# A change to a kernel

A Trainium2 kernel in Tile. Each change is traced through the code before it is run; then its result is given, and at the end why.

## The inputs

From the reference program:

~~~python
D_MODEL = 1024
BATCH = 1
SEQ = 256
DEPTH = 1
HEAD_DIM = 64
ATTN_GROUPS = ((128, 1), (512, 4), (2048, 16))
N_GROUPS = len(ATTN_GROUPS)
ATTN_HEADS_PER_GROUP = 4
ATTN_GROUP_WIDTH = ATTN_HEADS_PER_GROUP * HEAD_DIM
Q_BLOCK = 128
ROPE_THETA = 10000.0
RWKV_HEADS = 8
RWKV_WIDTH = RWKV_HEADS * HEAD_DIM
DECAY_LORA = 32
ICLR_LORA = 32
GATE_LORA = 96
RWKV_GN_EPS = 64e-5
D_FF = 4 * D_MODEL
PLE_DIM = 256
NORM_EPS = 1e-6
ATTN_QKV_COLS = 3 * N_GROUPS * ATTN_GROUP_WIDTH
RWKV_SPLITS = (RWKV_WIDTH, 2 * RWKV_WIDTH, 3 * RWKV_WIDTH,
               3 * RWKV_WIDTH + DECAY_LORA, 3 * RWKV_WIDTH + DECAY_LORA + ICLR_LORA)
RWKV_COLS = 3 * RWKV_WIDTH + DECAY_LORA + ICLR_LORA + GATE_LORA
GATE_COLS = 2 * D_MODEL
IN_COLS = ATTN_QKV_COLS + RWKV_COLS + GATE_COLS
SB_HEADS = 4
DSA_HEADS = 4
NSA_HEADS = 4
BRANCH_WIDTH = 4 * HEAD_DIM
IDX_HEADS = 4
IDX_DIM = 64
DSA_TOPK = 256
CMP_LEN = 32
CMP_STRIDE = 16
CMP_HIDDEN = 128
SEL_LEN = 64
SEL_TOPN = 16
WINDOW = 512
def setup_inputs(seed=0):
    out = dict(first_inputs(seed))
    for name, value in second_inputs(seed + 1).items():
        if name != "x":
            out[name + "_2"] = value
    return out
def setup_inputs(seed=0):
    import zlib
    import numpy as np
    out = dict(_drawn_inputs(seed))
    spreads = {}
    factors = {'rwkv_k_k': 6.16,
     'rwkv_k_a': 3.393,
     'rwkv_ln_w': 3.925,
     'rwkv_ln_b': 4.059,
     'mix_post_norm': 3.843,
     'ffn_pre_norm': 4.05,
     'ffn_post_norm': 4.598,
     'ple_post_norm': 4.829,
     'norm_mix_2': 3.307,
     'cmp_pos_k_2': 8.0,
     'cmp_w1_k_2': 3.588,
     'cmp_w2_k_2': 3.198,
     'cmp_pos_v_2': 6.583,
     'norm_mem_q_2': 8.0,
     'norm_mem_kv_2': 8.0,
     'norm_ffn_2': 2.813}
    for name, (base, spread) in spreads.items():
        noise = np.random.default_rng([zlib.crc32(name.encode()), seed]).standard_normal(out[name].shape)
        drawn = base * np.exp(spread * noise) if base else spread * noise
        out[name] = __import__('jax').numpy.asarray(drawn.astype(out[name].dtype))
    for name, factor in factors.items():
        out[name] = (out[name] * factor).astype(out[name].dtype)
    return out
~~~

## The kernel

This version passes the check below. Parts that the changes do not touch are left out, as marked.

~~~python
import math
from contextlib import ExitStack
import numpy as np
import concourse.bass as bass
import concourse.tile as tile
from concourse import mybir
from concourse._compat import with_exitstack
F32 = mybir.dt.float32
F32R = mybir.dt.float32r
I32 = mybir.dt.int32
AF = mybir.ActivationFunctionType
ALU = mybir.AluOpType
AX = mybir.AxisListType
PSUM = bass.MemoryType.PSUM
P = 128
S = 256
D = 1024
# ... lines 18 to 24 left out
_POFF = {}
# ... lines 26 to 44 left out
def _constants():
    c = np.zeros((P, NCST), np.float32)
    def put(name, a):
        a = np.asarray(a, np.float32).reshape(P, -1)
        c[:, _COFF[name]:_COFF[name] + a.shape[1]] = a
# ... lines 50 to 54 left out
    for window, dil in ((128, 1), (512, 4), (2048, 16)):
        groups.append((k <= q) & (q - k <= window) & ((q - k) % dil == 0))
    add = lambda ok: np.where(ok, 0.0, NEG)
    put("m0", np.concatenate([add(g[:P, :P]) for g in groups], 1))
    put("m1", np.concatenate([add(g[P:, :]) for g in groups], 1))
    put("caus", add(k <= q)[P:, :])
# ... lines 61 to 64 left out
    same = (i[:, None] // 64) == (i[None, :] // 64)
    put("tri2", np.concatenate([same & (i[:, None] <= i[None, :]), same & (i[:, None] < i[None, :])], 1))
    s64, t64 = np.arange(64)[:, None], np.arange(64)[None, :]
    half = np.concatenate([s64 <= t64, s64 < t64], 1)
    put("gtm", np.concatenate([half, half], 0))
# ... lines 70 to 87 left out
class Kern:
    def __init__(self, ctx, tc, I, out, dbg=None):
        self.ctx, self.tc, self.nc, self.I, self.out, self.dbg = ctx, tc, tc.nc, I, out, dbg or {}
# ... lines 91 to 109 stand in the diff
        t = pool.tile([P, n], F32, name="cst_" + which)
# ... lines 111 to 118 left out
    def dump(self, name, ap, dst=None):
        if name in self.dbg:
            d = self.dbg[name]
# ... lines 122 to 145 stand in the diff
        mm = self.nc.tensor.matmul
        h = xh[:, k, m * P:(m + 1) * P]
        l = xl[:, k, m * P:(m + 1) * P]
        mm(ps, h, w[0][:, cs:cs + cw], start=first, stop=False)
        mm(ps, h, w[1][:, cs:cs + cw], start=False, stop=False)
        mm(ps, l, w[0][:, cs:cs + cw], start=False, stop=last)
# ... lines 152 to 158 left out
    def lin_b(self, w, x, c0, cw, consume, nk=8):
        xh, xl = x
        ps = [self.pa.tile([P, 512], F32, name="accb", tag="acc")[:, :cw] for _ in range(2)]
        step = self.ksteps(nk, cw)
        for k0 in range(0, nk, step):
            ws = self.wload([(w[k0 * P:(k0 + step) * P, c0:c0 + cw], 0)], step, cw)
            for m in range(2):
                for k in range(step):
                    self.mm_b(ps[m], m, xh, xl, k0 + k, ws[k], 0, cw, k0 + k == 0, k0 + k == nk - 1)
        for m in range(2):
            consume(m, ps[m])
    def lin_a(self, w, x, pieces, consume, nk=8, starts=None):
        xh, xl = x
        cw = sum(n for _, n in pieces)
        starts = list(range(0, cw, P)) if starts is None else starts
        banks = [self.pa.tile([P, 2, 256], F32, name="acca", tag="acc") for _ in range((len(starts) + 1) // 2)]
        step = self.ksteps(nk, cw)
        for k0 in range(0, nk, step):
            srcs, o = [], 0
            for c0, n in pieces:
                srcs.append((w[k0 * P:(k0 + step) * P, c0:c0 + n], o))
                o += n
            ws = self.wload(srcs, step, cw)
            for i, cs in enumerate(starts):
                for k in range(step):
                    self.mm_a(banks[i // 2][:, i % 2, :], xh, xl, k0 + k, ws[k], cs, k0 + k == 0 and i % 2 == 0,
                              k0 + k == nk - 1 and (i % 2 == 1 or i == len(starts) - 1))
        for i in range(len(starts)):
            consume(i, banks[i // 2][:, i % 2, :])
    def rsqrt(self, ms, n, mul, add, floor=None):
        nc = self.nc
        v, h, t, y = (self.sm.tile([P, 8], F32, name=f"rs{i}", tag=f"rs{i}")[:, :n] for i in range(4))
        nc.vector.tensor_scalar(v, ms, float(mul), float(add), op0=ALU.mult, op1=ALU.add)
# ... lines 192 to 208 left out
    def row_rstd(self, srcs, n=D):
        nc = self.nc
        acc = self.sm.tile([P, 2], F32, name="ssq", tag="ssq")
# ... lines 212 to 217 left out
    def transposed(self, src, m, x, gain=None, nk=8):
        nc = self.nc
        xh, xl = x
        for k0 in range(0, nk, 4):
# ... lines 222 to 231 left out
    def norm_T(self, src, m, x, gain):
        nc = self.nc
        rstd = self.row_rstd([src])
        xn = self.jk.tile([P, 1024], F32, name="xn", tag="xn")
        nc.vector.tensor_scalar(xn, src, rstd, None, op0=ALU.mult)
        self.transposed(xn, m, x, gain)
    def xtile(self, pool, name, nk=8):
        return (pool.tile([P, nk, S], F32R, name=name + "h", tag=name + "h"),
                pool.tile([P, nk, S], F32R, name=name + "l", tag=name + "l"))
    def bcast(self, pool, name, n):
        t = pool.tile([P, n], F32, name="bc_" + name, tag="bc_" + name)
        ap = self.I[name]
        src = ap[0:1, :] if len(ap.shape) == 2 else ap.rearrange("(o n) -> o n", o=1)
        self.nc.gpsimd.dma_start(t, src.to_broadcast([P, n]))
        return t
    def softmax_rows(self, segs, dst, guard=False):
        nc = self.nc
        ns = len(segs)
        mx = self.sm.tile([P, 2], F32, name="mx", tag="mx")
        den = self.sm.tile([P, 1], F32, name="den", tag="den")
        o = 0
        for i, (ps, mask) in enumerate(segs):
            w = ps.shape[1]
            nc.vector.tensor_tensor_reduce(dst[:, o:o + w], ps, mask, -0.125, 3e38, ALU.add, ALU.min, mx[:, i:i + 1])
# ... lines 256 to 264 left out
    def rope(self, x, m, nh, ws, outs):
# ... lines 266 to 269 left out
        t1 = ws.tile([P, 8, 2, 32], F32, name="rp1", tag="rp1")[:, :nh]
        t2 = ws.tile([P, 8, 2, 32], F32, name="rp2", tag="rp2")[:, :nh]
# ... lines 272 to 276 left out
        for dst, h0 in outs:
            n = dst.shape[1]
            hs = slice(h0, h0 + n)
# ... lines 280 to 290 stand in the diff
                nc.tensor.matmul(ps[:, i, :w], q(2 * i + par), k(2 * i + par), start=True, stop=True)
            mx = self.sm.tile([P, 2], F32, name="mx2", tag="mx2")
            if mask is None:
                nc.vector.tensor_reduce(mx, ps, axis=AX.X, op=ALU.max)
                nc.vector.tensor_scalar(mx, mx, -0.125, None, op0=ALU.mult)
            for i in range(2):
                h = 2 * i + par
                if mask is None:
                    nc.scalar.activation(e[:, h, :w], ps[:, i, :w], AF.Exp, bias=mx[:, i:i + 1], scale=0.125, accum_out=den[:, h:h + 1])
# ... lines 300 to 306 stand in the diff
            for i in range(4):
                h, kt = (a + i) // nk, (a + i) % nk
                nc.tensor.transpose(tp[:, i, :], e[:, h, kt * P:(kt + 1) * P], self.ident)
            nc.scalar.copy(eT[:, a:a + 4, :], tp)
        ops = self.pw.tile([P, 4, 64], F32, name="o4", tag="w")
        for h in range(4):
            for kt in range(nk):
                nc.tensor.matmul(ops[:, h, :], eT[:, h * nk + kt, :], v(h, kt), start=kt == 0, stop=kt == nk - 1)
        nc.vector.reciprocal(den, den)
        return ops, den
    def rwkv_shift(self, pl, dst, ps, mu):
        nc = self.nc
        z = pl["a"].tile([P, 257], F32, name="z", tag="z", bufs=2)
        nc.gpsimd.memset(z[:, 0:1], 0.0)
        nc.scalar.copy(z[:, 1:257], ps)
        d = pl["a"].tile([P, 256], F32, name="zd", tag="zd")
        nc.vector.tensor_tensor(d, z[:, 0:256], z[:, 1:257], op=ALU.subtract)
        zz = z[:, 1:257]
        if len(dst.shape) == 3:
# ... lines 326 to 328 left out
    def rwkv_lora(self, pl, x):
# ... lines 330 to 333 left out
        A = pl["a"]
        one = pl["one"]
        lA = A.tile([P, S], F32, name="lA", tag="k")
        lB = one.tile([P, S], F32, name="lB")
        self.lin_a(W, x, [(base + 1536, 160)], lambda i, ps: shifted((lA, lB)[i], ps, self.p("mu", 12 + i)), starts=[0, 32])
        TW = A.tile([P, S], F32, name="TW", tag="tha")[0:64]
# ... lines 340 to 342 left out
        SG = A.tile([P, S], F32, name="SG", tag="r")
        nc.scalar.activation(SG, lB, AF.Tanh, scale=0.5)
        nc.vector.tensor_scalar(SG, SG, 0.5, 0.5, op0=ALU.mult, op1=ALU.add)
        wg = pl["b"].tile([P, 2, 512], F32, name="wg", tag="GT", bufs=2)
# ... lines 347 to 356 left out
        for m in range(2):
# ... lines 358 to 363 left out
            nc.scalar.copy(g[:, m, :], ps)
        hp = one.tile([P, 12], F32, name="hp")
        pa = self.par[:, _POFF["a0"]:_POFF["a0"] + 4]
        pk = self.par[:, _POFF["k_a"]:_POFF["k_a"] + 4]
        nc.vector.tensor_scalar(hp[:, 0:4], pa, 0.5, None, op0=ALU.mult)
# ... lines 369 to 371 left out
    def rwkv_pair(self, pl, q, j, st, x):
        nc = self.nc
        A = pl["a"]
        B = pl["b"]
        hp = q["hp"]
        k = A.tile([P, S], F32, name="k", tag="k")
        r = A.tile([P, S], F32, name="r", tag="r")
        rava = A.tile([P, 4, 4, 64], F32, name="rava", tag="rava", bufs=2)
        tha = A.tile([P, S], F32, name="tha", tag="tha")
        ps = self.pw.tile([P, S], F32, name="aps", tag="w")
        nc.tensor.matmul(ps, q["a2"][:, j * P:(j + 1) * P], q["lB"][0:32, :], start=True, stop=True)
        nc.scalar.activation(tha, ps, AF.Tanh, bias=hp[:, j:j + 1], scale=0.5)
# ... lines 384 to 390 stand in the diff
        rn = A.tile([P, S], F32, name="rn", tag="rn")
# ... lines 392 to 394 left out
        v4 = lambda t: t.rearrange("p (c t) -> p c t", t=64)
# ... lines 396 to 401 stand in the diff
        v2 = lambda t: t.rearrange("p (m t) -> p m t", t=P)
# ... lines 403 to 405 left out
        kk = A.tile([P, S], F32, name="kk", tag="kk")
        nc.vector.scalar_tensor_tensor(kk, k, self.p("k_k", j), rn, op0=ALU.mult, op1=ALU.mult)
        km = A.tile([P, S], F32, name="km", tag="km")
        nc.vector.tensor_scalar(km, tha, hp[:, 4 + j:5 + j], hp[:, 8 + j:9 + j], op0=ALU.mult, op1=ALU.add)
# ... lines 410 to 415 stand in the diff
        bkb = B.tile([P, 4, 3, 64], F32, name="bkb", tag="bkb")
        nc.vector.scalar_tensor_tensor(bkb[:, :, 0, :], v4(b2), 0.5, v4(Wi), op0=ALU.mult, op1=ALU.mult)
        nc.vector.tensor_tensor(bkb[:, :, 1, :], v4(km), v4(Wi), op=ALU.mult)
        nc.scalar.copy(bkb[:, :, 2, :], bkb[:, :, 0, :])
        wl = B.tile([P, 4], F32, name="wl", tag="wl4", bufs=2)
# ... lines 421 to 426 stand in the diff
        for m in range(2):
            nc.tensor.matmul(bps[:, m, :], rk[:, m * P:(m + 1) * P], self.c("bones2"), start=True, stop=True)
        nc.scalar.copy(st["bonus"][:, :, 2 * j:2 * j + 2], bps)
        vps = self.pw.tile([P, 2, P], F32, name="vps", tag="w")
        for m in range(2):
            vt = A.tile([P, P], F32, name="vt", tag="vt")
# ... lines 433 to 438 stand in the diff
            pr = slice(64 * e, 64 * e + 64)
# ... lines 440 to 443 left out
        AV = B.tile([P, 4, 2, 64], F32, name="AV", tag="AV", bufs=2)
        BK = B.tile([P, 4, 2, 64], F32, name="BK", tag="BK", bufs=2)
        for src, dst, o in ((rava, AV, 1), (bks.rearrange("p c (s t) -> p c s t", t=64), BK, 0)):
            for e in range(2):
                pr = slice(64 * e, 64 * e + 64)
                ps = self.pw.tile([P, 4, 64], F32, name="avps", tag="w")
# ... lines 450 to 455 stand in the diff
            nc.gpsimd.tensor_copy(Nf[pr], GT[pr, :, e, 64:128])
        bd = st["bd"][0]
        bcast64 = lambda n: self.c(n)[:, None, :].to_broadcast([P, 4, 64])
        def blockdiag(dst, src, mask=None):
            ps = self.pw.tile([64, 4, P], F32, name="bdps", tag="w")
            for c in range(4):
                nc.tensor.transpose(ps[:, c, :], src[:, c, :], self.ident)
            for e in range(2):
                pr = slice(64 * e, 64 * e + 64)
                nc.scalar.copy(dst[pr, :, pr], ps[:, :, pr])
# ... lines 466 to 472 left out
        NY = B.tile([P, 4, 2, 64], F32, name="NY", tag="NY", bufs=3)
# ... lines 474 to 477 left out
        NY2 = B.tile([P, 4, 2, 64], F32, name="NY", tag="NY", bufs=3)
# ... lines 479 to 484 stand in the diff
                n = B.tile([P, 4, 2, 64], F32, name="NY", tag="NY", bufs=3)
                nc.scalar.copy(n[:, :, 0, :], ps[:, :, 0:64])
                nc.vector.tensor_tensor(n[:, :, 1, :], NY2[:, :, 1, :], ps[:, :, 64:128], op=ALU.add)
                NY2 = n
            else:
                ps = mm4(BD, NY2[:, :, 1, :], 64)
# ... lines 491 to 504 stand in the diff
        ps = self.pw.tile([P, 4, 64], F32, name="x0ps", tag="w")
        for c in range(4):
            for e in range(2):
                me, ot = slice(64 * e, 64 * e + 64), slice(64 - 64 * e, 128 - 64 * e)
                nc.tensor.matmul(ps[me, c, :], GT[ot, c, e, 64:128], AV[ot, c, e, :], start=True, stop=True)
        nc.scalar.copy(X0, ps)
        ps = self.pw.tile([P, 4, 64], F32, name="abps", tag="w")
        for c in range(4):
            for e in range(2):
                me = slice(64 * e, 64 * e + 64)
                nc.tensor.matmul(ps[me, c, :], AV[me, c, e, :], Y[me, c, :], start=True, stop=True)
        nc.scalar.copy(AB, ps)
        ps = self.pw.tile([P, 4, 64], F32, name="u0ps", tag="w")
        for c in range(4):
            for e in range(2):
                me = slice(64 * e, 64 * e + 64)
                nc.tensor.matmul(ps[me, c, :], Y[me, c, :], X0[me, c, :], start=True, stop=True)
        nc.scalar.copy(U0, ps)
# ... lines 523 to 528 stand in the diff
            else:
                ps = self.pw.tile([P, 64], F32, name="ups", tag="w")
# ... lines 531 to 534 left out
            Sn = st["S"][j % 2][c % 2]
            if c < 3:
# ... lines 537 to 539 left out
                for e, me in enumerate(halves):
                    if Sp is None:
                        nc.vector.tensor_copy(Sn[me, e, :], ps[me, :])
                    else:
                        nc.vector.scalar_tensor_tensor(Sn[me, e, :], Sp[me, e, :], wl[me, c:c + 1], ps[me, :], op0=ALU.mult, op1=ALU.add)
            hs = halves[c % 2]
            yps = self.pw.tile([P, 2, 64], F32, name="yps", tag="w")
            if Sp is not None:
                nc.tensor.matmul(yps[hs].rearrange("p e v -> p (e v)"), rava[:, c, 0, :], Sp.rearrange("p e v -> p (e v)"), start=True, stop=False)
            for e in range(2):
                nc.tensor.matmul(yps[hs, e, :], GT[:, c, e, 0:64], AV[:, c, e, :], start=Sp is None, stop=Sp is None or e == 1)
            nc.scalar.copy(st["y"][hs, c // 2, 2 * j:2 * j + 2, :], yps[hs])
            Sp = Sn
    def rwkv_out(self, pl, q, st, x, gb):
        nc = self.nc
        T = pl["t"]
        for m in range(2):
            y = st["y"][:, m]
            b3 = lambda t: t[:, :, None].to_broadcast([P, 8, 64])
            s = self.sm.tile([P, 8], F32, name="gns", tag="gns")
            nc.vector.tensor_reduce(s, y, axis=AX.X, op=ALU.add)
            nc.vector.tensor_scalar(s, s, 1.0 / 64, None, op0=ALU.mult)
            yc = T.tile([P, 8, 64], F32, name="yc", tag="NY", bufs=3)
            nc.vector.tensor_tensor(yc, y, b3(s), op=ALU.subtract)
            sq = T.tile([P, 8, 64], F32, name="ysq", tag="NY", bufs=3)
            nc.scalar.activation(sq, yc, AF.Square)
            v = self.sm.tile([P, 8], F32, name="gnv", tag="gnv")
            nc.vector.tensor_reduce(v, sq, axis=AX.X, op=ALU.add)
# ... lines 568 to 572 left out
            bo = T.tile([P, 8, 64], F32, name="bo", tag="NY", bufs=3)
            nc.vector.tensor_tensor(bo, st["v"][:, m, :].rearrange("p (h d) -> p h d", d=64), b3(st["bonus"][:, m, :]), op=ALU.mult)
# ... lines 575 to 578 left out
    def dilated_project(self, A, x):
# ... lines 580 to 584 left out
        def qk(ci):
            def f(m, ps):
                t = A["t"].tile([P, 8, 64], F32, name="qkr", tag="qkr")
                self.rope(ps.rearrange("p (h d) -> p h d", d=64), m, 8, A["t"], [(t, 0)])
                tp = self.pw.tile([P, 4, P], F32, name="qktp", tag="w")
# ... lines 590 to 603 left out
    def dilated_attention(self, A, qkv, x):
        nc = self.nc
        qT, kT, v = qkv
        for m in range(2):
            w = P * (m + 1)
            o = A["t"].tile([P, 4, 64], F32, name="oat", tag="oat")
            for h in range(4):
# ... lines 611 to 613 left out
                mask = self.c("m1" if m else "m0")
# ... lines 615 to 629 left out
                eT = A["t"].tile([P, 6, P], F32, name="eT", tag="eT")
                for a in range(0, n, 4):
                    b = min(n, a + 4)
                    tp = self.pw.tile([P, 4, P], F32, name="etp", tag="w")
# ... lines 634 to 636 left out
                ops = self.pw.tile([P, 64], F32, name="ops", tag="w")
                for i in range(n):
                    g, kt = i // (m + 1), i % (m + 1)
# ... lines 640 to 653 left out
    def lin_b2(self, w, x, consume, nk=8):
        xh, xl = x
        ps = [[self.pa.tile([P, 512], F32, name="accw", tag="acc") for _ in range(2)] for _ in range(2)]
        step = 2
        for k0 in range(0, nk, step):
            ws = self.wload([(w[k0 * P:(k0 + step) * P, :], 0)], step, D)
# ... lines 660 to 665 left out
    def split_sb(self, src, h, l, scale=1.0):
        nc = self.nc
        nc.scalar.activation(h, src, AF.Copy, scale=scale)
        nc.vector.scalar_tensor_tensor(l, src, scale, h.bitcast(F32), op0=ALU.mult, op1=ALU.subtract)
    def gates(self, g, w, x, c0, n):
        for a in range(0, n, 512):
            self.lin_a(w, x, [(c0 + a, 512)],
                       lambda i, ps: self.nc.scalar.activation(g[:, a // P + i, :], ps, AF.Tanh, scale=0.5))
        return g
    def merge(self, pool, gate, ups, x):
# ... lines 676 to 678 left out
        for c4 in range(4):
            acc = None
            for b, (w, o, nk) in enumerate(ups):
                ws = self.wload([(w[:, c4 * 256:(c4 + 1) * 256], 0)], nk, 256)
                ps = self.pa.tile([P, 2, S], F32, name="up", tag="acc")
                for i in range(2):
                    for k in range(nk):
                        self.mm_a(ps[:, i, :], o[0], o[1], k, ws[k], i * P, k == 0, k == nk - 1)
                t = pool.tile([P, 2, S], F32, name="mg", tag="mg", bufs=3)
                nc.vector.scalar_tensor_tensor(t, gate[:, b * 8 + 2 * c4:b * 8 + 2 * c4 + 2, :], 1.0, ps, op0=ALU.add, op1=ALU.mult)
                if acc is not None:
                    nc.vector.tensor_tensor(t, t, acc, op=ALU.add)
                acc = t
            sl = slice(2 * c4, 2 * c4 + 2)
            self.split_sb(acc, xh[:, sl, :], xl[:, sl, :], 0.5)
    def ffn(self, x, w_in, w_out, nh, act, consume, width):
        ps = [[self.pa.tile([P, 512], F32, name="accf", tag="acc") for _ in range(2)] for _ in range(2)]
        nt = width // P
        def out(g, hh, hl):
            for t0 in range(0, nt, 2):
                k0 = g * nt + t0
                ws = self.wload([(w_out[k0 * P:(k0 + 2) * P, :], 0)], 2, D)
                for m in range(2):
                    for k in range(2):
                        for c in range(2):
                            self.mm_b(ps[m][c], m, hh, hl, t0 + k, ws[k], c * 512, 512, k0 + k == 0, k0 + k == nh // P - 1)
        with self.tc.tile_pool(name="hid", bufs=2) as hp:
            prev = None
            for g in range(nh // width):
                hh = hp.tile([P, nt, S], F32R, name="hh", tag="hh")
                hl = hp.tile([P, nt, S], F32R, name="hl", tag="hl")
                act(hp, x, w_in, g * width, nt, hh, hl)
                if prev is not None:
# ... lines 712 to 716 left out
    def act_relu2(self, hp, x, w, c0, nt, hh, hl):
# ... lines 718 to 727 stand in the diff
            nc.scalar.activation(r, ps, AF.Relu)
            q = hp.tile([P, 2, S], F32, name="rq", tag="rq")
            nc.vector.tensor_tensor(q, r, r, op=ALU.mult)
            sl = slice(2 * i, 2 * i + 2)
            nc.scalar.copy(hh[:, sl, :], q)
            nc.vector.tensor_tensor(hl[:, sl, :], q, hh[:, sl, :].bitcast(F32), op=ALU.subtract)
    def act_swiglu(self, hp, x, w, c0, nt, hh, hl):
        nc = self.nc
# ... lines 736 to 746 stand in the diff
            t = hp.tile([P, 2, S], F32, name="sw", tag="sw")
# ... lines 748 to 750 left out
            sl = slice(2 * i, 2 * i + 2)
            self.split_sb(t, hh[:, sl, :], hl[:, sl, :], 0.5)
    def block1(self):
        nc, tc, I, h = self.nc, self.tc, self.I, self.h
        mk = lambda es, name, bufs: es.enter_context(tc.tile_pool(name=name, bufs=bufs))
# ... lines 756 to 761 stand in the diff
                    nc.sync.dma_start(h[:, m, :], I["x"][m * P:(m + 1) * P, :])
                    self.norm_T(h[:, m, :], m, uT, "mix_pre_norm")
            oT = self.xtile(up, "oaT", 2)
            rT = self.xtile(up, "orT", 4)
            with ExitStack() as e2:
                pl = {"one": mk(e2, "rw1", 1), "a": mk(e2, "rwa", 1), "b": mk(e2, "rwb", 1)}
                self.consts(pl["one"], "rwkv")
                st = dict(
# ... lines 770 to 772 left out
                    S=[[pl["one"].tile([P, 2, 64], F32, name=f"S{a}{b}") for b in range(2)] for a in range(2)],
                    bd=[[pl["one"].tile([P, 4, P], F32, name=f"bd{a}{b}") for b in range(3)] for a in range(1)],
                )
                for t in st["bd"][0] + st["S"][0] + st["S"][1]:
                    nc.gpsimd.memset(t, 0.0)
# ... lines 778 to 796 stand in the diff
            self.lin_b2(I["w_out"], mT, lambda m, ps: self.post_norm_add(ps, m, gain, h))
            for m in range(2):
# ... lines 799 to 804 stand in the diff
                self.norm_T(h[:, m], m, fT, "ffn_pre_norm")
# ... lines 806 to 808 left out
            for m in range(2):
# ... lines 810 to 815 stand in the diff
            nc.scalar.dma_start(pin, I["p"].rearrange("(m p) d -> p m d", p=P))
            for m in range(2):
                self.transposed(pin[:, m], m, pT, nk=2)
            e0 = up.tile([P, 2, D], F32, name="e0")
            def half(m, ps):
                for c in range(2):
                    nc.scalar.mul(e0[:, m, c * 512:(c + 1) * 512], ps[c], 0.5)
            self.lin_b2(I["w_ple"], pT, half, nk=2)
# ... lines 824 to 827 left out
            def gated(m, ps):
                pieces = []
                for c in range(2):
                    cs = slice(c * 512, (c + 1) * 512)
                    t = self.jk.tile([P, 512], F32, name="pg", tag="pg", bufs=4)
                    nc.scalar.activation(t, ps[c], AF.Tanh, scale=0.5)
                    nc.vector.scalar_tensor_tensor(t, t, 1.0, e0[:, m, cs], op0=ALU.add, op1=ALU.mult)
                    pieces.append(t)
# ... lines 836 to 839 left out
    def columns2(self, pl, x):
        nc, I = self.nc, self.I
        W = I["w_in_2"]
        one, T = pl["one"], pl["t"]
        r = {}
        def t2(name, *shape):
            r[name] = one.tile([P, *shape], F32, name=name)
            return r[name]
        bT, aT, cT, dT = t2("bT", 4, S), t2("aT", 2, S), t2("cT", 3, S), t2("dT", 3, S)
# ... lines 849 to 851 left out
        def tr(t, dst, m, n):
            tp = self.pw.tile([P, 4, P], F32, name="ctp", tag="w")
            for i in range(n):
                nc.tensor.transpose(tp[:, i, :], t[:, 2 * i:2 * i + 2, :].rearrange("p h d -> p (h d)"), self.ident)
            nc.scalar.copy(dst[:, :, m * P:(m + 1) * P], tp[:, :n, :])
        def tile8():
            return T.tile([P, 8, 64], F32, name="rt", tag="rt", bufs=2)
# ... lines 859 to 893 left out
    def half(h):
        return slice(64 * (h % 2), 64 * (h % 2) + 64)
# ... lines 896 to 898 left out
        of = o.rearrange("p h d -> p (h d)")
        self.dump(name, of, lambda d: d[m * P:(m + 1) * P, :])
        self.transposed(of, m, x, nk=2)
    def dsa(self, pl, r, x):
        nc = self.nc
        T = pl["t"]
        for m in range(2):
            w = P * (m + 1)
            caus = self.causal(m)
# ... lines 908 to 927 left out
            ops, rd = self.attn4(T, m, w, lambda h: r["aT"][self.half(h), h // 2, qs], lambda h: r["bT"][self.half(h), 0, :w], sb,
# ... lines 929 to 932 left out
    def compress(self, pl, kT, which):
        nc, I = self.nc, self.I
        T = pl["t"]
# ... lines 936 to 939 left out
        for par in range(2):
            pr = self.half(par)
            src = kT[pr, :].rearrange("p (b i two) -> p two i b", i=8, two=2)[:, par]
# ... lines 943 to 957 left out
    def nsa(self, pl, r, x):
        nc, I = self.nc, self.I
        one, T = pl["one"], pl["t"]
# ... lines 961 to 963 left out
        w2v = T.tile([P, 64], F32, name="w2v", tag="w2v")
# ... lines 965 to 971 left out
        g = self.compress(pl, r["dT"][:, 0, :], "v")
# ... lines 973 to 975 left out
        for m in range(2):
            w = P * (m + 1)
            qs = slice(m * P, (m + 1) * P)
            caus = self.causal(m)
            q = lambda h: r["cT"][self.half(h), h // 2, qs]
            gate = r["gc"][:, m, :].rearrange("p (h j) -> p j h", j=3)
            e = T.tile([P, 4, 15], F32, name="ec", tag="ec")
            den = self.sm.tile([P, 4], F32, name="denc", tag="denc")
            mask = self.c("cmpm")[:, 15 * m:15 * m + 15]
            mx = self.sm.tile([P, 4], F32, name="mxc", tag="mxc")
            for par in range(2):
                ps = self.pw.tile([P, 2, 16], F32, name="cps2", tag="w")
                for i in range(2):
                    nc.tensor.matmul(ps[:, i, :15], q(2 * i + par), kc[self.half(par), :], start=True, stop=True)
                for i in range(2):
                    h = 2 * i + par
                    nc.vector.tensor_tensor_reduce(e[:, h, :], ps[:, i, :15], mask, -0.125, 3e38, ALU.add, ALU.min, mx[:, h:h + 1])
# ... lines 993 to 997 left out
            tp = self.pw.tile([15, 4, P], F32, name="ctp2", tag="w")
            for h in range(4):
                nc.tensor.transpose(tp[:, h, :], e[:, h, :], self.ident)
            eT = T.tile([15, 4, P], F32, name="ecT", tag="ecT")
            nc.scalar.copy(eT, tp)
            ops = self.pw.tile([P, 4, 64], F32, name="oc4", tag="w")
            for h in range(4):
                nc.tensor.matmul(ops[:, h, :], eT[:, h, :], vc, start=True, stop=True)
            o = T.tile([P, 4, 64], F32, name="oc", tag="oc", bufs=2)
            t = T.tile([P, 4, 64], F32, name="oct", tag="oct", bufs=2)
            b = lambda a: a[:, :, None].to_broadcast([P, 4, 64])
# ... lines 1009 to 1015 stand in the diff
            self.put_heads(o, m, x, "o_c")
    def stick(self, pl, r, x):
        nc = self.nc
        T = pl["t"]
        qk = r["qk"]
        z = T.tile([P, 4, 384], F32, name="sz", tag="sz")
        sp = T.tile([P, 4, 384], F32, name="ssp", tag="ssp")
        for h in range(4):
            pr = self.half(h)
# ... lines 1025 to 1033 left out
        for h in range(4):
# ... lines 1035 to 1037 left out
            nc.vector.tensor_tensor(z[:, h, :], z[:, h, :], ps, op=ALU.subtract)
        nc.scalar.activation(z, z, AF.Exp)
        for p2 in range(2):
            ps = self.pw.tile([P, S], F32, name="oaps", tag="w")
            for e in range(2):
                h = 2 * p2 + e
                pr = self.half(h)
                hs = slice(h * 64, h * 64 + 64)
# ... lines 1046 to 1048 left out
    def add_to_h(self, m, ps):
        for c in range(2):
            cs = slice(c * 512, (c + 1) * 512)
            self.nc.vector.tensor_tensor(self.h[:, m, cs], ps[c], self.h[:, m, cs], op=ALU.add)
    def block2(self):
        nc, tc, I, h = self.nc, self.tc, self.I, self.h
        mk = lambda es, name, bufs: es.enter_context(tc.tile_pool(name=name, bufs=bufs))
        dumph = lambda n: [self.dump(n, h[:, m], lambda d: d[m * P:(m + 1) * P, :]) for m in range(2)]
# ... lines 1057 to 1062 stand in the diff
                    self.norm_T(h[:, m], m, uT, "norm_mix_2")
            xa, xb, xc = (self.xtile(up, n, 2) for n in ("xa", "xb", "xc"))
            gt = up.tile([P, 24, S], F32, name="gate2")
            with ExitStack() as e2:
                pl = {"one": mk(e2, "m21", 1), "t": mk(e2, "m2t", 1)}
# ... lines 1068 to 1076 stand in the diff
            self.lin_b2(I["w_out_2"], mT, self.add_to_h)
# ... lines 1078 to 1083 stand in the diff
            for m in range(2):
# ... lines 1085 to 1090 left out
            self.lin_a(I["w_mem_kv_2"], memT, [(0, 256)], lambda i, ps: nc.scalar.copy(kT[:, i, :], ps))
            self.lin_b(I["w_mem_kv_2"], memT, 256, 256, lambda m, ps: nc.scalar.copy(vm[:, m, :], ps))
# ... lines 1093 to 1095 left out
            self.lin_a(I["w_mem_q_2"], hT, [(0, 256)], lambda i, ps: nc.scalar.copy(qT[:, i, :], ps))
            xo = self.xtile(up, "xo", 2)
            for m in range(2):
                qs = slice(m * P, (m + 1) * P)
                ops, rd = self.attn4(T, m, S, lambda hh: qT[self.half(hh), hh // 2, qs], lambda hh: kT[self.half(hh), hh // 2, :], None,
                                     lambda hh, kt: vm[:, kt, hh * 64:hh * 64 + 64])
                o = T.tile([P, 4, 64], F32, name="om", tag="om", bufs=2)
                nc.vector.tensor_tensor(o, ops, rd[:, :, None].to_broadcast([P, 4, 64]), op=ALU.mult)
                self.put_heads(o, m, xo, "o_mem")
            self.lin_b2(I["w_mem_o_2"], xo, self.add_to_h, nk=2)
# ... lines 1106 to 1111 stand in the diff
                self.norm_T(h[:, m], m, fT, "norm_ffn_2")
# ... lines 1113 to 1115 left out
            for m in range(2):
                rstd = self.row_rstd([h[:, m]])
                o = self.jk.tile([P, D], F32, name="fin", tag="fin", bufs=2)
# ... lines 1119 to 1121 left out
def tile_kernel(ctx, tc, I, out, dbg=None):
    I = dict(I)
    for n, a in I.items():
        while len(a.shape) > 2 and a.shape[0] == 1:
            a = a[0]
        I[n] = a
# ... lines 1128 to 1137 left out
def prepare(inputs):
    g = {k: np.ascontiguousarray(v) for k, v in inputs.items()}
    a = {n: g[n] for n in _DIRECT}
    par = np.zeros((P, NPAR), np.float32)
    def put(name, v):
        v = np.asarray(v).reshape(-1, P).T
        par[:, _POFF[name]:_POFF[name] + v.shape[1]] = v
# ... lines 1145 to 1160 left out
    I = {n: nc.dram_tensor(f"in_{n}_dram", a.shape, mybir.dt.from_np(a.dtype), kind="ExternalInput").ap() for n, a in arrays.items()}
# ... lines 1162 to 1166 left out
~~~

## The check

Each version is built for the chip and then run in the instruction-level simulator with its race detector on. The run must end, and the outputs must be finite and agree with the reference within bounds. A version can fail by a data race, a semaphore race, a deadlock, NaN or inf, wrong values, a read of memory that it has not written, or a refusal by the build. The simulator fills memory that was never written with NaN and refuses most reads of bytes that still belong to an earlier tile. Tile gives a tile its slot at its first write; tiles of one tag take their slots in the order in which the code first writes them, while other ready work may be reordered; a deadlock over slots is found when the kernel is built.

## Change 1, to the kernel above

~~~diff
--- before.py
+++ after.py
@@ -91,19 +91,27 @@
         nc = self.nc
         pool = lambda name, bufs, **k: ctx.enter_context(tc.tile_pool(name=name, bufs=bufs, **k))
         self.cp = pool("const", 1)
-        self.wr = pool("wraw", 2)
+        self.wr = pool("wraw", 4)
         self.wh = pool("wh", 4)
         self.wl = pool("wl", 4)
         self.sm = pool("small", 4)
+        self.sm0 = self.sm
+        self.sm1 = pool("small1", 2)
         self.hp = pool("resid", 1)
         self.h = self.hp.tile([P, 2, D], F32, name="h")
-        self.pa = pool("pacc", 4, space=PSUM)
-        self.pw = pool("pwork", 4, space=PSUM)
         self.cst = {}
         self.consts(self.cp, "all")
         self.par = self.cp.tile([P, NPAR], F32, name="par")
         nc.scalar.dma_start(self.par, I["par"])
         self.ident = self.c("ident")
+    def psum(self, es, acc, **streams):
+        tp = lambda n, b: es.enter_context(self.tc.tile_pool(name=n, bufs=b, space=PSUM))
+        self.pa = tp("pacc", acc)
+        self.streams = {n: (tp("pw_" + n, b), self.sm0 if n == "w" else self.sm1)
+                        for n, b in streams.items()}
+        self.stream(next(iter(streams)))
+    def stream(self, n):
+        self.pw, self.sm = self.streams[n]
     def consts(self, pool, which):
         o = _COFF[_CSETS[which][0][0]]
         n = sum(w for _, w in _CSETS[which])
@@ -122,24 +130,22 @@
             self.nc.gpsimd.dma_start(d if dst is None else dst(d), ap)
     def wload(self, srcs, kt, cols):
         nc = self.nc
-        n = kt * cols
-        raw = self.wr.tile([P, 2048], F32, name="wraw", tag="wraw")[:, :n].rearrange("p (k c) -> p k c", k=kt)
-        for src, off in srcs:
-            nc.sync.dma_start(raw[:, :, off:off + src.shape[1]], src.rearrange("(k p) c -> p k c", p=P))
-        step = kt // 2 if n > 1024 else kt
+        step = max(1, 1024 // cols)
         res = []
         for k0 in range(0, kt, step):
-            h = self.wh.tile([P, 1024], F32R, name="wh", tag="wh")[:, :step * cols].rearrange("p (k c) -> p k c", k=step)
-            l = self.wl.tile([P, 1024], F32R, name="wl", tag="wl")[:, :step * cols].rearrange("p (k c) -> p k c", k=step)
-            r = raw[:, k0:k0 + step, :]
-            nc.scalar.copy(h, r)
-            nc.vector.tensor_tensor(l, r, h.bitcast(F32), op=ALU.subtract)
-            res += [(h[:, k, :], l[:, k, :]) for k in range(step)]
+            n = min(step, kt - k0)
+            raw, h, l = (pool.tile([P, 1024], dt, name=nm, tag=nm)[:, :n * cols].rearrange("p (k c) -> p k c", k=n)
+                         for pool, dt, nm in ((self.wr, F32, "wraw"), (self.wh, F32R, "wh"), (self.wl, F32R, "wl")))
+            for src, off in srcs:
+                nc.sync.dma_start(raw[:, :, off:off + src.shape[1]], src[k0 * P:(k0 + n) * P, :].rearrange("(k p) c -> p k c", p=P))
+            nc.scalar.copy(h, raw)
+            nc.vector.tensor_tensor(l, raw, h.bitcast(F32), op=ALU.subtract)
+            res += [(h[:, k, :], l[:, k, :]) for k in range(n)]
         return res
     @staticmethod
     def ksteps(nk, cw):
-        step = max(1, min(nk, 2048 // cw))
-        while nk % step or (step * cw > 1024 and step % 2):
+        step = max(1, min(nk, 1024 // cw))
+        while nk % step:
             step -= 1
         return step
     def mm_b(self, ps, m, xh, xl, k, w, cs, cw, first, last):
@@ -280,11 +286,11 @@
             d = dst.rearrange("p h (two d) -> p h two d", two=2)
             nc.vector.tensor_tensor(d[:, :, 0, :], t1[:, hs, 0, :], t2[:, hs, 0, :], op=ALU.subtract)
             nc.vector.tensor_tensor(d[:, :, 1, :], t1[:, hs, 1, :], t2[:, hs, 1, :], op=ALU.add)
-    def attn4(self, ws, m, w, q, k, mask, v):
+    def attn4(self, ws, m, w, q, k, mask, v, t=""):
         nc = self.nc
         nk = w // P
         den = self.sm.tile([P, 4], F32, name="den4", tag="den4")
-        e = ws.tile([P, 4, S], F32, name="e4", tag="e4", bufs=2)
+        e = ws.tile([P, 4, S], F32, name="e4", tag="e4" + t)
         for par in range(2):
             ps = self.pw.tile([P, 2, S], F32, name="s4", tag="w")
             for i in range(2):
@@ -300,7 +306,7 @@
                 else:
                     nc.vector.tensor_tensor_reduce(e[:, h, :w], ps[:, i, :w], mask, -0.125, 3e38, ALU.add, ALU.min, mx[:, i:i + 1])
                     nc.scalar.activation(e[:, h, :w], e[:, h, :w], AF.Exp, bias=mx[:, i:i + 1], scale=-1.0, accum_out=den[:, h:h + 1])
-        eT = ws.tile([P, 8, P], F32, name="eT4", tag="eT4", bufs=2)
+        eT = ws.tile([P, 8, P], F32, name="eT4", tag="eT4" + t)
         n = 4 * nk
         for a in range(0, n, 4):
             tp = self.pw.tile([P, 4, P], F32, name="etp4", tag="w")
@@ -384,7 +390,7 @@
         dsts = (r, k, rava[:, :, 2, :])
         self.lin_a(self.I["w_in"], x, [(2304 + i * 512 + j * P, P) for i in range(3)],
                    lambda i, ps: self.rwkv_shift(pl, dsts[i], ps, self.p("mu", 4 * i + j)))
-        sq = A.tile([P, S], F32, name="sq", tag="sq")
+        sq = A.tile([P, S], F32, name="sq", tag="rk")
         nc.scalar.activation(sq, k, AF.Square, scale=self.p("k_k", j))
         ps = self.pw.tile([P, S], F32, name="ssps", tag="w")
         nc.tensor.matmul(ps, self.c("bones"), sq, start=True, stop=True)
@@ -396,6 +402,7 @@
         cps = self.pw.tile([P, 2, 256], F32, name="cps", tag="w")
         for m in range(2):
             nc.tensor.matmul(cps[:, m, :], q["lw"][:, m, j * P:(j + 1) * P], self.c("tri2"), start=True, stop=True)
+        yield
         Wc = A.tile([P, S], F32, name="Wc", tag="Wc")
         Wx = A.tile([P, S], F32, name="Wx", tag="Wx")
         Wi = A.tile([P, S], F32, name="Wi", tag="Wi")
@@ -410,6 +417,7 @@
         nc.vector.tensor_tensor(km, km, k, op=ALU.mult)
         b2 = A.tile([P, S], F32, name="b2", tag="b2")
         nc.vector.scalar_tensor_tensor(b2, tha, 1.0, kk, op0=ALU.add, op1=ALU.mult)
+        yield
         nc.vector.tensor_tensor(rava[:, :, 0, :], v4(r), v4(Wc), op=ALU.mult)
         nc.vector.scalar_tensor_tensor(rava[:, :, 1, :], v4(kk), -1.0, v4(Wx), op0=ALU.mult, op1=ALU.mult)
         nc.scalar.copy(rava[:, :, 3, :], rava[:, :, 1, :])
@@ -421,6 +429,7 @@
         nc.vector.tensor_copy(wl, v4(Wc)[:, :, 63])
         bks = B.tile([P, 4, 192], F32, name="bks", tag="bks")
         nc.vector.tensor_tensor(bks, bkb.rearrange("p c s t -> p c (s t)"), wl[:, :, None].to_broadcast([P, 4, 192]), op=ALU.mult)
+        yield
         rk = A.tile([P, S], F32, name="rk", tag="rk")
         nc.vector.scalar_tensor_tensor(rk, r, self.p("r_k", j), km, op0=ALU.mult, op1=ALU.mult)
         bps = self.pw.tile([P, 2, 2], F32, name="bps", tag="w")
@@ -433,6 +442,7 @@
             nc.gpsimd.tensor_copy(vt.rearrange("p (c t) -> p c t", t=64), rava[:, 2 * m:2 * m + 2, 2, :])
             nc.tensor.transpose(vps[:, m, :], vt, self.ident)
         nc.scalar.copy(st["v"][:, :, j * P:(j + 1) * P], vps)
+        yield
         GT = B.tile([P, 4, 2, P], F32, name="GT", tag="GT", bufs=2)
         gtm = self.c("gtm")
         for e in range(2):
@@ -450,6 +460,7 @@
                 for c in range(4):
                     nc.tensor.transpose(ps[:, c, :], src[pr, c, o + e:o + e + 2, :].rearrange("p s t -> p (s t)"), self.ident[pr, pr])
                 nc.scalar.copy(dst[:, :, e, :], ps)
+        yield "lock"
         Nf = B.tile([P, 4, 64], F32, name="Nf", tag="Nf")
         for e in range(2):
             pr = slice(64 * e, 64 * e + 64)
@@ -479,6 +490,7 @@
         nc.vector.tensor_copy(NY2[:, :, 0, :], ps)
         nc.gpsimd.tensor_copy(NY2[:, :, 1, :], NY[:, :, 1, :])
         for step in range(3):
+            yield
             BD = blockdiag(bd[2 - step % 2], NY2[:, :, 0, :])
             if step < 2:
                 ps = mm4(BD, NY2.rearrange("p c s t -> p c (s t)"), P)
@@ -491,14 +503,17 @@
                 Y = B.tile([P, 4, 64], F32, name="Y", tag="Y", bufs=2)
                 nc.vector.tensor_tensor(Y, NY2[:, :, 1, :], ps, op=ALU.add)
         for mask, b in (("mskE", 1), ("mskF", 2)):
+            yield
             BD = blockdiag(bd[b], Y)
             ps = mm4(BDN, Y, 64)
             X = B.tile([P, 4, 64], F32, name="X", tag="X")
             nc.vector.tensor_tensor(X, ps, bcast64(mask), op=ALU.mult)
+            yield
             ps = mm4(BD, X, 64)
             Y2 = B.tile([P, 4, 64], F32, name="Y", tag="Y", bufs=2)
             nc.vector.tensor_tensor(Y2, Y, ps, op=ALU.add)
             Y = Y2
+        yield "free"
         X0 = B.tile([P, 4, 64], F32, name="X0", tag="X0")
         U0 = B.tile([P, 4, 64], F32, name="U0", tag="U0", bufs=2)
         AB = B.tile([P, 4, 64], F32, name="AB", tag="AB", bufs=2)
@@ -523,6 +538,7 @@
         Sp = None
         halves = [slice(0, 64), slice(64, 128)]
         for c in range(4):
+            yield
             if Sp is None:
                 for e, me in enumerate(halves):
                     nc.vector.tensor_copy(AV[me, c, e, :], U0[me, c, :])
@@ -718,10 +734,10 @@
         nc = self.nc
         xh, xl = x
         banks = [self.pw.tile([P, 2, S], F32, name="fi", tag="w") for _ in range(nt // 2)]
-        for k0 in range(0, 8, 4):
-            ws = self.wload([(w[k0 * P:(k0 + 4) * P, c0:c0 + nt * P], 0)], 4, nt * P)
+        for k0 in range(0, 8, 2):
+            ws = self.wload([(w[k0 * P:(k0 + 2) * P, c0:c0 + nt * P], 0)], 2, nt * P)
             for i in range(nt):
-                for k in range(4):
+                for k in range(2):
                     self.mm_a(banks[i // 2][:, i % 2, :], xh, xl, k0 + k, ws[k], i * P, k0 + k == 0 and i % 2 == 0, k0 + k == 7 and i % 2 == 1)
         for i, ps in enumerate(banks):
             r = hp.tile([P, 2, S], F32, name="rl", tag="rl")
@@ -736,11 +752,11 @@
         xh, xl = x
         half = w.shape[1] // 2
         banks = [self.pw.tile([P, 2, S], F32, name="fi", tag="w") for _ in range(nt)]
-        for k0 in range(0, 8, 4):
-            rows = slice(k0 * P, (k0 + 4) * P)
-            ws = self.wload([(w[rows, c0:c0 + nt * P], 0), (w[rows, half + c0:half + c0 + nt * P], nt * P)], 4, 2 * nt * P)
+        for k0 in range(0, 8, 2):
+            rows = slice(k0 * P, (k0 + 2) * P)
+            ws = self.wload([(w[rows, c0:c0 + nt * P], 0), (w[rows, half + c0:half + c0 + nt * P], nt * P)], 2, 2 * nt * P)
             for i in range(2 * nt):
-                for k in range(4):
+                for k in range(2):
                     self.mm_a(banks[i // 2][:, i % 2, :], xh, xl, k0 + k, ws[k], i * P, k0 + k == 0 and i % 2 == 0, k0 + k == 7 and i % 2 == 1)
         for i in range(nt // 2):
             a1, a2 = banks[i], banks[nt // 2 + i]
@@ -756,6 +772,8 @@
         with ExitStack() as es:
             up = mk(es, "u1", 1)
             uT = self.xtile(up, "uT")
+            ep = ExitStack()
+            self.psum(ep, 3, w=3, a=2)
             with ExitStack() as e2:
                 self.jk = mk(e2, "jk", 1)
                 for m in range(2):
@@ -778,19 +796,41 @@
                 A = {"one": mk(e2, "at1", 1), "t": mk(e2, "att", 1)}
                 self.consts(A["one"], "dil")
                 q = self.rwkv_lora(pl, uT)
-                for j in range(4):
-                    self.rwkv_pair(pl, q, j, st, uT)
+                waiting = [self.rwkv_pair(pl, q, j, st, uT) for j in range(4)]
+                active, locked, blocked = [], None, set()
+                while waiting or active:
+                    if waiting and len(active) < 2 and (not active or locked is active[0]):
+                        active.append(waiting.pop(0))
+                    for g in list(active):
+                        if g in blocked and locked is not None:
+                            continue
+                        if g in blocked:
+                            blocked.discard(g)
+                            locked = g
+                        try:
+                            r = next(g)
+                        except StopIteration:
+                            active.remove(g)
+                            continue
+                        if r == "lock":
+                            blocked.add(g)
+                        elif r == "free":
+                            locked = None
                 pl["t"] = pl["b"]
                 gb = pl["b"].tile([P, 2, 512], F32, name="gb", tag="GT", bufs=2)
                 for i, n in enumerate(("rwkv_ln_w", "rwkv_ln_b")):
                     nc.gpsimd.dma_start(gb[:, i, :], I[n][0:1, :].to_broadcast([P, 512]))
                 self.rwkv_out(pl, q, st, rT, [gb[:, 0, :], gb[:, 1, :]])
+                self.stream("a")
                 qkv = self.dilated_project(A, uT)
                 self.dilated_attention(A, qkv, oT)
+                self.stream("w")
             g1 = mk(es, "g1", 1)
             gate = self.gates(g1.tile([P, 16, S], F32, name="gate1"), I["w_in"], uT, 4000, 2 * D)
             mT = self.xtile(g1, "mT")
             self.merge(g1, gate, [(I["w_attn_up"], oT, 2), (I["w_rwkv_up"], rT, 4)], mT)
+            ep.close()
+            self.psum(es, 4, w=4)
             self.jk = mk(es, "jk1", 1)
             nc.scalar.dma_start(h, I["x"].rearrange("(m p) d -> p m d", p=P))
             gain = self.bcast(self.jk, "mix_post_norm", D)
@@ -799,6 +839,7 @@
                 self.dump("h1", h[:, m], lambda d: d[m * P:(m + 1) * P, :])
         with ExitStack() as es:
             up = mk(es, "f1", 1)
+            self.psum(es, 4, w=4)
             self.jk = mk(es, "jk2", 1)
             fT = self.xtile(up, "fT")
             for m in range(2):
@@ -810,6 +851,7 @@
                 self.dump("h2", h[:, m], lambda d: d[m * P:(m + 1) * P, :])
         with ExitStack() as es:
             up = mk(es, "pl1", 1)
+            self.psum(es, 4, w=4)
             self.jk = mk(es, "jk3", 1)
             pT = self.xtile(up, "pT", 2)
             pin = up.tile([P, 2, 256], F32, name="pin")
@@ -1009,7 +1051,7 @@
             nc.vector.tensor_tensor(den, den, gate[:, 0, :], op=ALU.mult)
             nc.vector.tensor_tensor(o, ops, b(den), op=ALU.mult)
             for j, (ki, v) in enumerate(((1, r["vs"]), (2, r["vw"]))):
-                ops, rd = self.attn4(T, m, w, q, lambda h: r["dT"][self.half(h), ki, :w], caus, lambda h, kt: v[:, kt, :])
+                ops, rd = self.attn4(T, m, w, q, lambda h: r["dT"][self.half(h), ki, :w], caus, lambda h, kt: v[:, kt, :], "n")
                 nc.vector.tensor_tensor(rd, rd, gate[:, 1 + j, :], op=ALU.mult)
                 nc.vector.tensor_tensor(t, ops, b(rd), op=ALU.mult)
                 nc.vector.tensor_tensor(o, o, t, op=ALU.add)
@@ -1057,6 +1099,8 @@
         with ExitStack() as es:
             up = mk(es, "u2", 1)
             uT = self.xtile(up, "uT2")
+            ep = ExitStack()
+            self.psum(ep, 3, w=3, a=2)
             with ExitStack() as e2:
                 self.jk = mk(e2, "jk4", 1)
                 for m in range(2):
@@ -1068,9 +1112,13 @@
                 self.consts(pl["one"], "two")
                 r = self.columns2(pl, uT)
                 self.dsa(pl, r, xb)
+                self.stream("a")
                 self.nsa(pl, r, xc)
                 self.stick(pl, r, xa)
+                self.stream("w")
                 gate = self.gates(gt, I["w_in_2"], uT, 2128, 3 * D)
+            ep.close()
+            self.psum(es, 4, w=4)
             gp = mk(es, "g2", 1)
             mT = self.xtile(gp, "mT2")
             self.merge(gp, gate, [(I["w_up_2"][b], o, 2) for b, o in enumerate((xa, xb, xc))], mT)
@@ -1078,6 +1126,7 @@
             dumph("h4")
         with ExitStack() as es:
             up = mk(es, "mm", 1)
+            self.psum(es, 4, w=4)
             self.jk = mk(es, "jk5", 1)
             T = mk(es, "mmt", 1)
             memT = self.xtile(up, "memT")
@@ -1106,6 +1155,7 @@
             dumph("h5")
         with ExitStack() as es:
             up = mk(es, "f2", 1)
+            self.psum(es, 4, w=4)
             self.jk = mk(es, "jk6", 1)
             fT = self.xtile(up, "fT2")
             for m in range(2):
~~~

### Trace

1. Hunks in order.
- `__init__`: `wraw` goes from 2 to 4 bufs, pool `small1` (2 bufs) is added, and the fixed PSUM pools go. `psum()` and `stream()` pick `pa`, `pw` and `sm`.
- `wload`/`ksteps`: raw tiles shrink to 1024 columns, and the DMA is done per piece.
- `attn4`: `e4` and `eT4` lose `bufs=2` and gain a tag suffix.
- `rwkv_pair`: `sq` moves to tag `rk`, and yields turn the function into a generator.
- `act_relu2`, `act_swiglu`: k steps of 2.
- `block1`: PSUM 3+3+2, a scheduler loop over the pairs, stream `a`, then 4+4.
- Later blocks: 4+4 each. `block2` again starts with 3+3+2. `nsa` passes "n".

2. PSUM banks. `psum(ep, 3, w=3, a=2)` gives 3+3+2 = 8 banks. `ep.close()` precedes `psum(es, 4, w=4)`, again 8, and the other blocks open 4+4 in an `es` that closes. The Trainium skill's PSUM page gives 8 banks of 2 KiB per partition, so all of these fit. In `block1`, SBUF pool `g1` is opened before `ep.close()` and outlives it. `ep` holds only PSUM pools, and no newer PSUM pool is open at that point, so within PSUM the nesting holds.

3. Does a user with four `acc` tiles run while `acc` is 3? `lin_b2` and `ffn` take four. In block 1, `lin_b2(I["w_out"]...)` stands after `psum(es, 4, w=4)`, and in block 2 `w_out_2` does too. Within the ep phase: `lin_b` takes 2, `gates` has 512 columns, so 4 starts and 2 banks, a pair's `lin_a` has 384 columns, so 3 starts and 2 banks, and `merge` takes one at a time. The calls inside `columns2` are left out, so nothing is concluded about them.

4. `wload` and `ksteps`. For cw=384: min(8, 2)=2, 8%2=0, so kt=2; `1024//384`=2, one tile of 768. For cw=160: 6, 5, then 4; one tile of 640. For cw=512: 2, filling 1024. `lin_b2`: cols 1024, step 1, two tiles for k0=0 and 1. `merge` with nk=4: 4x256=1024, one tile. Source rows `src[k0*P:(k0+n)*P, :]` match n slices of raw, so each (h, l) keeps its k. At most two `wh` slots of four are live per load. The raw bytes are written over the same offsets before `nc.scalar.copy(h, raw)`; 4 x 4 KiB equals the old 2 x 8 KiB.

5. FFN. `range(0, 8, 2)` gives k0=0,2,4,6; the last term is 6+1=7, which carries stop, and the first is 0, which carries start on the even half only. The odd half finds clear bits and overwrites, as the Trainium skill's PSUM page states for groups with disjoint columns in one bank. The flags are the same as under steps of 4.

6. Scheduler, first trips. `waiting` has 4 generators. A (j=0) runs alone, because B needs `locked is active[0]`. A yields at cps, b2, bks, vps, then "lock" and is put in `blocked`. On the next pass `locked` is None, so A takes the lock and runs to the first step yield, s0. Next pass B joins: A to s1, B to its cps yield. Later: A s2, m0a, m0b, m1a, m1b, free; B reaches "lock" four passes after its first yield and waits. When A yields "free", B takes the lock in the same pass. No state leaves both blocked, as the holder is never in `blocked`.

7. Middle and last trips. After free, A runs X0, AB, U0 to its c=0 yield, then one chunk per pass, finishing on the fifth pass while B is at m1a. C joins next pass, since B is `active[0]` and locked. C reaches cps while B goes to m1b. When C asks for the lock, B has freed it. D joins after B ends, with C locked. At most two pairs are live, and D finishes alone.

8. Slots crossing generators. Live across A's locked and chunk phases are `rava`, `GT`, `AV`, `BK`, `wl4`, `U0` and `AB`, each `bufs=2`. The third holder, C, starts after A is exhausted. Single-buffer `k`, `r`, `tha`, `Wc`, `km`, `b2`, `bkb`, `bks`, `rk` and `vt` are read in the printed lines only before the lock, and B starts after that. `NY`, `X`, `Nf` are used inside the lock. A's final `Y` is read after "free": B's segment in that pass stops at s0 and allocates no `Y`; A reads `Y` on the next pass, and B writes its first `Y` after s2. So no slot is awaited from a reader that lies behind its own waiter.

9. Shared persistent tiles. `bd` is filled by `blockdiag` only between lock and free. `S[j % 2]` is shared by A and C, which do not overlap, and by B and D likewise. `st["y"]`, `st["v"]` and the bonus slices are per j. Tile derives dependencies from these accesses in trace order. The few lines left out of the chunk loop are not judged.

10. PSUM held over a yield: `cps` is the only printed `w` tile written before a yield and read after it. While B holds it, A runs one step segment with `bdps` and the `mm4` result, two tiles: 1+2 = 3 slots. While C holds it, B's work before C resumes is only `mm4(BD, X, 64)`, one tile. Can `cps` readers be stuck? They write `Wc`, `Wx` and `Wi`, whose former readers all lie in A's finished prefix. Closed.

11. `sq` on tag `rk`: `sq` is read by the `ssps` matmul, then `rk` is written in the same pair; B's `sq` follows A's `bps` matmuls, the last readers of A's `rk`. Shape is [P,256] for both.

12. Stream `a` with 2 banks. In `attn4` each `s4` is consumed within its `par` trip, each `etp4` is copied before the next, and `o4` is alone. `softmax_rows` allots `mx` as [P, 2], so at most two score segments exist together, fitting two slots; `etp` and `ops` come after them. In `nsa`, `oc4` is consumed before `attn4` starts. `small1` with 2 bufs: `den4` is returned and used before the next call allocates; `mx2` is read within its `par`. The middle lines of `stick`, `compress` and the dilated attention are left out.

13. `attn4` tags: single `e4` and `eT4` serialise calls, but each call reads its own tiles before the next writes. With the "n" pair, block 2's mixer totals four 4 KiB slots, as before. `small1` adds only tiny columns, and dropping the `sq` tag returns 1 KiB. No new operand goes to GpSimd from PSUM; engines are unchanged.

14. Weighing: no fault follows from the printed lines. The riskiest new access is `cps`, held across a yield among three `w` slots, closed by the two-tile count of the step segment; next come the two-slot `a` stream, closed by `mx` of width 2, and `Y` after "free", closed by its read coming before B's first `Y`. Remaining doubt lies in lines left out that may hold several `a` or `acc` tiles. The forecast is a pass.

Verdict before the run: it passes the check (chance of passing: 79 in 100).

### Result

The version passed the check.

## Why change 1 passed

A near version deadlocked:

~~~text
DeadlockException: Deadlock detected!
Tile z_1397 (needed by I-1398, InstMemset from kernel.py::326) is waiting for a slot of tag 'z' (without tag= or offset=, a tile's tag is its name) of pool 'rwa' (bufs=2); all of that tag's slots are held by z_1017, z_1391.
Tile rava_894 (needed by I-1022, InstTensorScalarPtr from kernel.py::334) is waiting for a slot of tag 'rava' (without tag= or offset=, a tile's tag is its name) of pool 'rwa' (bufs=2); all of that tag's slots are held by rava_347, rava_588.
Tile wl_1105 (needed by I-1106, InstTensorCopy from kernel.py::429) is waiting for a slot of tag 'wl4' of pool 'rwb' (bufs=2); all of that tag's slots are held by wl_507, wl_778.
[cut]
~~~

From that version to this one (the hunks that bear on the fault; 6 others are left out):

~~~diff
--- before.py
+++ after.py
@@ -461,5 +461,5 @@
                     nc.tensor.transpose(ps[:, c, :], src[pr, c, o + e:o + e + 2, :].rearrange("p s t -> p (s t)"), self.ident[pr, pr])
                 nc.scalar.copy(dst[:, :, e, :], ps)
-        yield True
+        yield "lock"
         Nf = B.tile([P, 4, 64], F32, name="Nf", tag="Nf")
         for e in range(2):
@@ -504,15 +504,15 @@
                 nc.vector.tensor_tensor(Y, NY2[:, :, 1, :], ps, op=ALU.add)
         for mask, b in (("mskE", 1), ("mskF", 2)):
-            yield False
+            yield
             BD = blockdiag(bd[b], Y)
             ps = mm4(BDN, Y, 64)
             X = B.tile([P, 4, 64], F32, name="X", tag="X")
             nc.vector.tensor_tensor(X, ps, bcast64(mask), op=ALU.mult)
-            yield False
+            yield
             ps = mm4(BD, X, 64)
             Y2 = B.tile([P, 4, 64], F32, name="Y", tag="Y", bufs=2)
             nc.vector.tensor_tensor(Y2, Y, ps, op=ALU.add)
             Y = Y2
-        yield False
+        yield "free"
         X0 = B.tile([P, 4, 64], F32, name="X0", tag="X0")
         U0 = B.tile([P, 4, 64], F32, name="U0", tag="U0", bufs=2)
@@ -798,12 +798,23 @@
                 q = self.rwkv_lora(pl, uT)
                 waiting = [self.rwkv_pair(pl, q, j, st, uT) for j in range(4)]
-                active = [waiting.pop(0)]
-                while active:
+                active, locked, blocked = [], None, set()
+                while waiting or active:
+                    if waiting and len(active) < 2 and (not active or locked is active[0]):
+                        active.append(waiting.pop(0))
                     for g in list(active):
-                        r = next(g, None)
-                        if r is None:
+                        if g in blocked and locked is not None:
+                            continue
+                        if g in blocked:
+                            blocked.discard(g)
+                            locked = g
+                        try:
+                            r = next(g)
+                        except StopIteration:
                             active.remove(g)
-                        elif r and waiting:
-                            active.append(waiting.pop(0))
+                            continue
+                        if r == "lock":
+                            blocked.add(g)
+                        elif r == "free":
+                            locked = None
                 pl["t"] = pl["b"]
                 gb = pl["b"].tile([P, 2, 512], F32, name="gb", tag="GT", bufs=2)
~~~

The place most likely to break was the number of live pairs. `rava` and `wl4` have `bufs=2`, and each pair still reads them in its `for c in range(4)` chunks.

The near version admitted a new pair at every `yield True`, with no cap. After the first pair's lock point, the second reaches its own on the fifth pass. The third then starts while the first is at its second mask and its chunks are still ahead. Its first segment writes `rava[:, :, 2, :]`, and its third segment writes `wl`.

The message fits: `rava_894` waits on slots held by `rava_347` and `rava_588`, and `wl_1105` on `wl_507` and `wl_778`. These are likely the third pair's tiles against the first two. The wait on `z` is likely a knock-on effect, since `rwkv_shift` reads `z` to write `rava`.

Here `len(active) < 2` holds the third pair back until the first raises `StopIteration`, when its last readers are already traced. The rule is from the message and the stated slot behaviour: a third write may not precede the last readers of both holders when those readers themselves wait for that write or for work behind it.

The test `if g in blocked and locked is not None` with "lock" and "free" also keeps the shared `bd` with one pair at a time. What the near version would compute there is not run.

On a chip. No chip run of this version is shown, and a pass in the simulator leaves that open.

The trace in hindsight. The forecast was right. Steps 6 to 8 decided it: two live pairs at most, and a third only after the first is exhausted. Recounted, the first pair reaches "free" on the seventh pass after the second joins and ends on the twelfth, with the second at its second mask, as step 7 says. Step 10 leaves out the fourth pair's `cps`, held across one blockdiag-and-`mm4` segment, so the same 1+2 holds. Step 12 rested on left-out lines of the dilated attention, `stick` and `compress`, and step 3 left `columns2` open. The pass settles those doubts for the build and the simulator only.

To carry over. When a generator scheduler interleaves loop bodies, count the bodies live at once against the smallest `bufs` of any tile still read in the last segment, and find the line that caps admission.
